# A change to a kernel

A Trainium2 kernel in Tile. Each change is traced through the code before it is run; then its result is given, and at the end why.

## The inputs

From the reference program:

~~~python
D_MODEL = 2048
BATCH = 1
SEQ = 256
DEPTH = 1
CHUNK = 64
SSD_HEAD_DIM = 64
SSD_INNER = D_MODEL
SSD_HEADS = SSD_INNER // SSD_HEAD_DIM
SSD_GROUPS = 8
SSD_HEADS_PER_GROUP = SSD_HEADS // SSD_GROUPS
SSD_STATE = 128
CONV_WIDTH = 4
XBC_DIM = SSD_INNER + 2 * SSD_GROUPS * SSD_STATE
S5_WIDTH = D_MODEL // 2
S5_GROUP_CH = 16
S5_GROUPS = S5_WIDTH // S5_GROUP_CH
S5_STATE = 64
N_EXPERT_GROUPS = 4
EXPERTS_PER_GROUP = 8
N_EXPERTS = N_EXPERT_GROUPS * EXPERTS_PER_GROUP
TOP_K_INNER = 2
EXPERT_FF = D_MODEL // 4
MOE_BLOCK = 128
IN_SIZES = (SSD_INNER, XBC_DIM, SSD_HEADS, S5_WIDTH, 2 * D_MODEL)
IN_DIM = sum(IN_SIZES)
IN_SPLITS = tuple(int(s) for s in np.cumsum(IN_SIZES)[:-1])
RMS_EPS = 1e-6
kernel_name = "hybrid_ssd_s5_hmoe_block"
~~~

The reference program's inputs, by name, type and shape:

~~~text
x: float32 [1, 256, 2048]
norm_mix_w: float32 [1, 2048]
w_in: float32 [1, 2048, 11296]
conv_w: float32 [1, 4, 4096]
conv_b: float32 [1, 4096]
dt_bias: float32 [1, 32]
a_log: float32 [1, 32]
d_ssd: float32 [1, 32]
norm_ssd_w: float32 [1, 2048]
w_a_up: float32 [1, 2048, 2048]
s5_lambda_re: float32 [1, 64, 64]
s5_lambda_im: float32 [1, 64, 64]
s5_log_dt: float32 [1, 64]
s5_b_re: float32 [1, 64, 64, 16]
s5_b_im: float32 [1, 64, 64, 16]
s5_c_re: float32 [1, 64, 16, 64]
s5_c_im: float32 [1, 64, 16, 64]
s5_d: float32 [1, 1024]
w_glu: float32 [1, 1024, 1024]
w_b_up: float32 [1, 1024, 2048]
gate_b: float32 [1, 4096]
w_out: float32 [1, 2048, 2048]
norm_ffn_w: float32 [1, 2048]
w_route_group: float32 [1, 2048, 4]
b_route_group: float32 [1, 4]
w_route_expert: float32 [1, 2048, 32]
b_route_expert: float32 [1, 32]
w_exp_gate: float32 [1, 32, 2048, 512]
w_exp_up: float32 [1, 32, 2048, 512]
w_exp_down: float32 [1, 32, 512, 2048]
norm_final_w: float32 [2048]
~~~

## The kernel

This version passes the check below. Parts that the changes do not touch are left out, as marked.

~~~python
import math
from collections import deque
import numpy as np
import concourse.bass as bass
import concourse.tile as tile
from concourse import mybir
F32 = mybir.dt.float32
F32R = mybir.dt.float32r
AF = mybir.ActivationFunctionType
ALU = mybir.AluOpType
PSUM = bass.MemoryType.PSUM
DRAM = bass.MemoryType.DRAM
P = 128
T = 256
DM = 2048
KT = DM // P
# ... lines 17 to 25 left out
CW2 = float(np.float32(TWO_PI - CW1) // np.float32(2.0 ** -21) * np.float32(2.0 ** -21))
CW3 = TWO_PI - CW1 - CW2
EPS = 1e-6
TWO_PI_DN = float(np.nextafter(np.float32(TWO_PI), np.float32(0)))
NE = 32
CONST_COLS = {}
def make_consts():
    parts, off = [], 0
    def add(name, a):
        nonlocal off
# ... lines 36 to 40 left out
        parts.append(b)
    p = np.arange(P)
    tri = (p[None, :] >= p[:, None])
    add("ident", np.eye(P))
    add("mask", np.concatenate([tri, np.ones((P, P)), tri], 1))
    add("iota", np.broadcast_to(np.arange(T), (P, T)))
    add("below", p[:, None] < p[None, :])
# ... lines 48 to 52 left out
    return np.concatenate(parts, 1)
# ... lines 54 to 62 left out
def hybrid_block(tc, A, cst_d, out_d, dbg=None, upto="all", cap=64):
    nc = tc.nc
    V, S, PE, SP, G = nc.vector, nc.scalar, nc.tensor, nc.sync, nc.gpsimd
    dbg = dbg or {}
    opened = []
    def dump(name, ap, dst=None):
        if name in dbg:
            SP.dma_start(out=dbg[name] if dst is None else dst(dbg[name]), in_=ap)
    def pool(name, bufs=1, side="left", space=None):
        kw = {"reuse_waits": "tile"} if space is None else {"space": space}
        p = tc.tile_pool(name=name, bufs=bufs, side=side, **kw)
        opened.append(p)
        return p, p.__enter__()
    def close(p):
        opened.remove(p)
        p.__exit__(None, None, None)
    x_d = A["x"][0]
    w_in = A["w_in"][0]
    const_m, const = pool("const", side="right")
    wp_m, wp = pool("wp", side="left")
    ps_m, ps = pool("ps", side="left", space=PSUM)
    dr_m, dr = pool("dr", space=DRAM)
    def psA(shape, name):
        return ps.tile(shape, F32, tag="mm", name=name, bufs=2)
    def psB(shape, name, tag, bufs):
        return ps.tile(shape, F32, tag=tag, name=name, bufs=bufs)
    cst = const.tile([P, CONSTS.shape[1]], F32, name="cst")
    def C(name, rows=P):
        o, n = CONST_COLS[name]
        return cst[:rows, o:o + n]
    ident = C("ident")
    iota = C("iota")
    UW = 4
# ... lines 96 to 102 stand in the diff
    class Stream:
        def __init__(self):
            self.units = []
            self.raw = {}
            self.wh = {}
            self.split = {}
            self.nl = 0
            self.nh = 0
            self.ns = 0
        def load(self):
            if self.nl >= len(self.units):
                return
            u = self.units[self.nl]
            t = wp.tile([P, UW, 512], F32, name="raw", bufs=RAWB)
            SP.dma_start(out=t, in_=u["w"][u["k0"] * P:(u["k0"] + UW) * P, u["c0"]:u["c0"] + 512]
                         .rearrange("(k p) n -> p k n", p=P))
            self.raw[self.nl] = t
            self.nl += 1
        def hi_next(self):
            i, h = divmod(self.nh, 2)
            if i >= len(self.units):
                return
            wh = wp.tile([P, 2, 512], F32R, name="wh", bufs=WHB)
            S.activation(wh, self.raw[i][:, 2 * h:2 * h + 2], AF.Copy)
            self.wh[self.nh] = wh
            self.nh += 1
        def lo_next(self):
            i, h = divmod(self.ns, 2)
            if i >= len(self.units):
                return
            wl = wp.tile([P, 2, 512], F32R, name="wl", bufs=WLB)
            wh = self.wh.pop(self.ns)
            V.tensor_tensor(wl, self.raw[i][:, 2 * h:2 * h + 2], wh.bitcast(F32), op=ALU.subtract)
            self.split[self.ns] = (wh, wl)
            if h == 1:
                del self.raw[i]
            self.ns += 1
    st = Stream()
    def add_block(w, c0, kt, hi, lo, evac, mode="w", before=None):
        for k0 in range(0, kt, UW):
            st.units.append(dict(w=w, c0=c0, k0=k0, first=(k0 == 0), last=(k0 + UW == kt), hi=hi, lo=lo,
                                 evac=evac, mode=mode, before=before if k0 == 0 else None))
    cur = {}
    late = {}
    def mm_half(hh):
        i, h = divmod(hh, 2)
        u = st.units[i]
        if u["first"] and h == 0:
            cur["ps"] = psA([P, 4, T] if u["mode"] == "w" else [P, 2, 512], "acc")
        acc = cur["ps"]
        wh, wl = st.split.pop(hh)
        for k2 in range(2):
# ... lines 155 to 157 left out
            lk = u["last"] and h == 1 and k2 == 1
            if u["mode"] == "w":
                for cb in range(4):
                    cs = slice(cb * P, cb * P + P)
                    PE.matmul(acc[:, cb], wh[:, k2, cs], hi, start=fk and cb % 2 == 0, stop=False,
                              skip_group_check=True)
                    PE.matmul(acc[:, cb], wh[:, k2, cs], lo, start=False, stop=False,
                              skip_group_check=True)
                    PE.matmul(acc[:, cb], wl[:, k2, cs], hi, start=False, stop=lk,
                              skip_group_check=True)
            else:
                for tb in range(2):
                    ts = slice(tb * P, tb * P + P)
                    PE.matmul(acc[:, tb], hi[:, ts], wh[:, k2], start=fk, stop=False)
                    PE.matmul(acc[:, tb], lo[:, ts], wh[:, k2], start=False, stop=False)
                    PE.matmul(acc[:, tb], hi[:, ts], wl[:, k2], start=False, stop=lk)
        return acc if u["last"] and h == 1 else None
    hT_m, hTp = pool("hT", side="left")
    hTh = hTp.tile([P, KT, T], F32R, name="hTh")
    hTl = hTp.tile([P, KT, T], F32R, name="hTl")
    up_m, up = pool("up", side="right")
    s5_m, s5 = pool("s5", side="right")
    init_m, init = pool("init", side="left")
    xt = [init.tile([P, DM], F32, name=f"x{b}", tag=f"x{b}") for b in range(2)]
# ... lines 182 to 186 left out
    wdt = init.tile([P, KT, NH], F32, name="wdt")
    hcol = const.tile([NH, 3], F32, name="hcol")
    SP.dma_start(out=xt[0], in_=x_d[0:P])
    SP.dma_start(out=xt[1], in_=x_d[P:T])
    S.dma_start(out=s5q[:, 0], in_=A["s5_lambda_re"][0].rearrange("(a b) n -> a (b n)", b=2))
    S.dma_start(out=s5q[:, 1], in_=A["s5_lambda_im"][0].rearrange("(a b) n -> a (b n)", b=2))
    S.dma_start(out=s5s[:, 0:2], in_=A["s5_log_dt"][0].rearrange("(a b) -> a b", b=2))
    S.dma_start(out=cst[:, :P], in_=cst_d[:, :P])
    S.dma_start(out=rows[VEC["nmix"]:VEC["nmix"] + 16, 0], in_=A["norm_mix_w"][0].rearrange("(r p) -> r p", p=P))
    for n, src in (("convb", A["conv_b"]), ("nssd", A["norm_ssd_w"]),
                   ("s5d", A["s5_d"]), ("gateb", A["gate_b"]), ("nffn", A["norm_ffn_w"])):
        r = src.shape[-1] // P
        SP.dma_start(out=rows[VEC[n]:VEC[n] + r, 0], in_=src[0].rearrange("(r p) -> r p", p=P))
    SP.dma_start(out=rows[:, 1], in_=A["conv_w"][0].rearrange("k (r p) -> (k r) p", p=P))
    for j, n in enumerate(("dt_bias", "a_log", "d_ssd")):
        G.dma_start(out=hcol[:, j:j + 1], in_=A[n][0].rearrange("(h o) -> h o", o=1))
    def load_rest():
        SP.dma_start(out=wdt, in_=w_in[:, C_DT:C_DT + NH].rearrange("(k p) n -> p k n", p=P))
        SP.dma_start(out=cst[:, P:], in_=cst_d[:, P:])
        for j, (bs, cs) in enumerate((("s5_b_re", "s5_c_re"), ("s5_b_im", "s5_c_im"))):
            SP.dma_start(out=bn[:, j], in_=A[bs][0].rearrange("(a b) n c -> (b n) a c", b=2))
            SP.dma_start(out=cn[:, j], in_=A[cs][0].rearrange("(a b) c n -> (b c) a n", b=8))
    cols = const.tile([P, 2, P], F32, name="cols")
    kcol = const.tile([P, 5], F32, name="kcol")
    for j, v in enumerate((EPS, math.pi / 2, -math.pi / 2, -0.5, -0.25)):
        V.memset(kcol[:, j:j + 1], v)
    k_eps, k_hpi, k_nhpi, k_nhalf, k_nquart = (kcol[:, j:j + 1] for j in range(5))
    ones = const.tile([P, P], F32, name="ones")
    V.memset(ones, 1.0)
# ... lines 216 to 222 left out
    def prep_cols():
        pt = psB([P, 2, P], "ptc", "ssd", 2)
        PE.transpose(pt[:, 0, :NV1], rows[:NV1, 0], ident[:NV1, :NV1])
        PE.transpose(pt[:, 1], rows[:, 1], ident)
# ... lines 227 to 229 left out
    def prep_dch():
        sd = const.tile([NH, 16], F32, name="sd")
        V.tensor_scalar(sd, C("sel", NH), hcol[:, 2:3], None, op0=ALU.mult)
        pt = psB([P, 16], "ptd", "ssd", 2)
        PE.matmul(pt, C("e32", NH), sd, start=True, stop=True)
# ... lines 235 to 243 left out
        V.tensor_tensor(o, a, b, op=op)
    def ts(o, a, s1, s2, op0, op1):
        V.tensor_scalar(o, a, s1, s2, op0=op0, op1=op1)
# ... lines 247 to 265 left out
        S.activation(sn, f, AF.Sin, scale=math.pi)
        S.activation(cs_, f, AF.Abs)
        S.activation(cs_, cs_, AF.Sin, scale=-math.pi, bias=k_hpi[:NGP])
# ... lines 269 to 272 left out
        V.scalar_tensor_tensor(ai, sn, 2.0, cs_, op0=ALU.mult, op1=ALU.mult)
# ... lines 274 to 286 left out
        pt = psB([P, 5, NGP], "pts", "bu", 2)
        for j, src in enumerate((mag, fh, fl, cr, ci)):
# ... lines 289 to 294 left out
    ssq = const.tile([P, 2], F32, name="ssq")
    rr = const.tile([P, 2], F32, name="rr")
    def norm_first():
# ... lines 298 to 315 left out
        for q in range(4):
            for b in range(2):
                pt = psB([P, 4, P], "pth", *(("ssd", 2), ("bu", 2))[n % 2])
                n += 1
                for k in range(4):
                    kk = q * 4 + k
# ... lines 322 to 376 left out
        G.dma_start(out=acs_d, in_=v[:, 7])
        yield 2.2
        pt = psB([P, 5, NH], "ptd2", "ssd", 2)
        i32 = ident[:NH, :NH]
        for j, src in enumerate((v[:, 7, :P], v[:, 0, :P], v[:, 7, P:], dtT[:, :P], dtT[:, P:])):
# ... lines 382 to 461 left out
    def rot_gen():
        def project(ct, jj):
# ... lines 464 to 467 left out
            for c in range(2):
                for j in (2 * jj, 2 * jj + 1):
                    rs = slice(32 * j, 32 * j + 32)
                    PE.matmul(bus[j][:, c], lB[rs, ct, c], uT[rs, ct], start=(c == 0), stop=(c == 1),
                              skip_group_check=True)
# ... lines 473 to 556 left out
    SSD = {"done": 0}
# ... lines 558 to 597 left out
    def cb_gen(half):
# ... lines 599 to 602 left out
        for g in range(5):
            if g < 4:
                pc = psB([P, 3 * P], "pc", "ssd", 2)
# ... lines 606 to 624 left out
    def ssd_gen(g):
        sp = SSD["p"]
        xT = SSD["x", g // 2]
        c2 = 2 * (g % 2)
        hs = slice(4 * g, 4 * g + 4)
        bc = sp.tile([P, 4, T], F32, name="bc")
        src = acs_d[4 * g:4 * g + 4]
        G.dma_start(out=bc.rearrange("p a b -> p (a b)"),
                    in_=bass.AP(tensor=src.tensor, offset=src.offset, ap=[[0, P], [1, 4 * T]]))
# ... lines 634 to 654 left out
        py = psB([P, 2, T], "py", "ssd", 2)
# ... lines 656 to 662 left out
        for e in range(2):
            ct = 2 * g + e
            V.scalar_tensor_tensor(SSD["ys"][:, ct], xT[:, c2 + e], dch[:, ct:ct + 1], py[:, e], op0=ALU.mult, op1=ALU.add)
        SSD["done"] = g + 1
        if g == 7:
            queue("ssd", ya_gen())
        yield 0.8
    for half in range(2):
        add_block(w_in, C_B + 512 * half, KT, hi, lo, ev_bc("Bt", half), before=open_ssd if half == 0 else None)
        add_block(w_in, C_C + 512 * half, KT, hi, lo, ev_bc("Ct", half))
        for j in (2 * half, 2 * half + 1):
            add_block(w_in, C_X + 512 * j, KT, hi, lo, ev_x(j))
    zdone = set()
    def ev_z(j):
        def f(acc):
            ys = SSD["ys"]
            cs = slice(4 * j, 4 * j + 4)
            pl, tag = ((SSD["p"], "Bt"), (SSD["p"], "Ct"), (SSD["yp"], "sz"), (SSD["yp"], "sz"))[j]
            sz = pl.tile([P, 4, T], F32, name="sz", tag=tag)
            S.activation(sz, acc, AF.Silu)
            if j == 0:
                late["sq"] = SSD["yp"].tile([P, T], F32, name="sqacc")
                V.memset(late["sq"], 0.0)
            yield 0.0, 1.0
            while SSD["done"] < 2 * j + 2:
# ... lines 688 to 690 left out
            S.activation(sz, ys[:, cs], AF.Square)
            yield 0.0, 1.0
            for cb in range(4):
                V.tensor_tensor(late["sq"], late["sq"], sz[:, cb], op=ALU.add)
# ... lines 695 to 697 left out
    def ya_gen():
        while 1 not in zdone:
            yield None
        dump("ys", SSD["ys"])
        close(SSD["m"])
        late["ya_m"], p = pool("ya", side="left")
# ... lines 704 to 707 left out
        for j in range(4):
            while j not in zdone:
                yield None
            for ct in range(4 * j, 4 * j + 4):
                S.activation(late["yah"][:, ct], ys[:, ct], AF.Copy, scale=vcol("nssd", ct))
            yield 0.0, 1.6
            for ct in range(4 * j, 4 * j + 4):
                V.scalar_tensor_tensor(late["yal"][:, ct], ys[:, ct], vcol("nssd", ct), late["yah"][:, ct].bitcast(F32),
                                       op0=ALU.mult, op1=ALU.subtract)
            yield 1.5
        yield from rn_gen()
    def rn_gen():
        pr = psB([P, T], "prn", "ssd", 2)
        PE.matmul(pr, ones, late["sq"], start=True, stop=True)
# ... lines 722 to 724 left out
        S.activation(rh, pr, AF.Sqrt, scale=1.0 / DM, bias=k_eps)
        yield 0.0
        V.reciprocal(rh, rh)
        V.tensor_scalar(rh, rh, 0.5, None, op0=ALU.mult)
        yield 1.0
    for j in range(4):
        add_block(w_in, C_Z + 512 * j, KT, hi, lo, ev_z(j))
    def open_gates():
        run_all("ev", "ssd")
        dump("yg", SSD["ys"])
        close(SSD["ys_m"])
        late["ga_m"], late["gp"] = pool("ga", side="right")
        late["ga"] = late["gp"].tile([P, 16, T], F32, name="ga")
    def open_gb():
        run_all("ev")
        close(late["ya_m"])
        late["gb_m"], late["gp"] = pool("gb", side="right")
        late["gb"] = late["gp"].tile([P, 16, T], F32, name="gb")
    def ev_g(n, j):
        def f(acc):
            for cb in range(4):
                ct = 4 * j + cb
                o = ct + (16 if n == "gb" else 0)
                S.activation(late[n][:, ct], acc[:, cb], AF.Tanh, scale=0.5, bias=hgb[:, o:o + 1])
# ... lines 749 to 751 left out
    for j in range(4):
        add_block(w_in, C_GA + 512 * j, KT, hi, lo, ev_g("ga", j), before=open_gates if j == 0 else None)
    def ev_a(j):
        def f(acc):
            g = late["ga"][:, 4 * j:4 * j + 4]
            V.scalar_tensor_tensor(g, g, 1.0, acc, op0=ALU.add, op1=ALU.mult)
            yield 1.15
            V.tensor_tensor(g, g, late["rh"][:, None, :].to_broadcast([P, 4, T]), op=ALU.mult)
            yield 1.15
        return f
    for j in range(4):
        add_block(A["w_a_up"][0], 512 * j, KT, lambda k: late["yah"][:, k], lambda k: late["yal"][:, k], ev_a(j))
    for j in range(4):
        add_block(w_in, C_GB + 512 * j, KT, hi, lo, ev_g("gb", j), before=open_gb if j == 0 else None)
    def need_v():
        run_all("tab", "rot")
        run_all("ev")
        close(hT_m)
        late["mg_m"], p = pool("mg", side="left")
        late["mgh"] = p.tile([P, 16, T], F32R, name="mgh")
        late["mgl"] = p.tile([P, 16, T], F32R, name="mgl")
    def ev_glu(j):
        def f(acc):
            cs = slice(4 * j, 4 * j + 4)
            th = late["gp"].tile([P, 4, T], F32, name="gth")
            S.activation(th, acc, AF.Tanh, scale=0.5)
            yield 0.0
            V.scalar_tensor_tensor(uT[:, cs], th, 1.0, uT[:, cs], op0=ALU.add, op1=ALU.mult)
            yield 1.1
            yh = s5.tile([P, 4, T], F32R, name="yh", tag="s5p", bufs=4)
            yl = s5.tile([P, 4, T], F32R, name="yl", tag="s5p", bufs=4)
            late["y", j] = (yh, yl)
            S.activation(yh, uT[:, cs], AF.Copy, scale=0.25)
            yield 0.0
            V.scalar_tensor_tensor(yl, uT[:, cs], 0.25, yh.bitcast(F32), op0=ALU.mult, op1=ALU.subtract)
            yield 1.1
        return f
    for j in range(2):
        add_block(A["w_glu"][0], 512 * j, 8, lambda k: late["vh"][:, k], lambda k: late["vl"][:, k], ev_glu(j),
                  before=need_v if j == 0 else None)
    def ev_b(j):
        def f(acc):
            cs = slice(4 * j, 4 * j + 4)
            t = late["gb"][:, cs]
            V.scalar_tensor_tensor(t, t, 1.0, acc, op0=ALU.add, op1=ALU.mult)
            yield 1.1
            V.scalar_tensor_tensor(t, t, 0.5, late["ga"][:, cs], op0=ALU.mult, op1=ALU.add)
            yield 1.1
            S.activation(late["mgh"][:, cs], t, AF.Copy)
            yield 0.0
            V.tensor_tensor(late["mgl"][:, cs], t, late["mgh"][:, cs].bitcast(F32), op=ALU.subtract)
            yield 1.1
            if j == 3:
                dump("mg", late["gb"])
        return f
    def need_y():
        run_all("ev")
# ... lines 809 to 814 stand in the diff
        close(late["ga_m"])
        close(s5_m)
        close(up_m)
        late["x1_m"], p = pool("x1p", side="right")
        late["x1"] = p.tile([P, 2, DM], F32, name="x1")
        late["x1p"] = p
        for b in range(2):
            SP.dma_start(out=late["x1"][:, b], in_=x_d[b * P:(b + 1) * P])
        R["wr"] = p.tile([P, KT, 36], F32, name="wr")
        R["br"] = p.tile([P, 36], F32, name="br")
        for o, n, w, b_ in ((0, 4, "w_route_group", "b_route_group"), (4, 32, "w_route_expert", "b_route_expert")):
            G.dma_start(out=R["wr"][:, :, o:o + n], in_=A[w][0].rearrange("(k p) n -> p k n", p=P))
# ... lines 827 to 835 stand in the diff
            s = slice(512 * j, 512 * j + 512)
# ... lines 837 to 844 stand in the diff
    def rt_gen(j):
        x1 = late["x1"]
        if j == 0:
            R["lg"] = psB([P, 2, 36], "lg", "bu", 2)
            nf = VEC["nffn"]
            V.tensor_tensor(R["wr"], R["wr"], cols[:, 0, nf:nf + 16, None].to_broadcast([P, KT, 36]), op=ALU.mult)
        xT = late["x1p"].tile([P, 4, T], F32, name="x1T", bufs=2)
        for b in range(2):
            pt = psB([P, 4, P], "ptr", "ssd", 2)
# ... lines 854 to 861 stand in the diff
                          start=(j == 0 and k == 0 and b == 0), stop=(j == 3 and k == 3), skip_group_check=True)
        yield 0.0
    for j in range(4):
        add_block(A["w_out"][0], 512 * j, KT, lambda k: late["mgh"][:, k], lambda k: late["mgl"][:, k], ev_o(j), mode="x",
                  before=open_out if j == 0 else None)
    Q = {n: deque() for n in ("ev", "prep", "prep2", "ssd", "rt", "tab", "rot")}
    def queue(name, gen):
        Q[name].append(gen)
    def advance(name):
        while Q[name]:
            try:
                c = next(Q[name][0])
                return c if isinstance(c, tuple) else (c or 0.0, 0.0)
            except StopIteration:
                Q[name].popleft()
        return None
# ... lines 878 to 909 stand in the diff
    for _ in range(RAWB):
        st.load()
    load_rest()
    s5_disc()
    for _ in norm_first():
        pass
    queue("prep", prep_dt())
    queue("prep2", prep_s5())
    while st.ns < WLB - 1:
        st.hi_next()
        st.lo_next()
    bud = (0.0, 0.0)
    for hh in range(2 * last_unit):
        i, h = divmod(hh, 2)
        if h == 0:
# ... lines 925 to 935 stand in the diff
        bud = [min(b, 0.0) + n for b, n in zip(bud, BUD)]
        for name in ("ev", "ssd", "rt", "prep", "prep2", "rot", "tab"):
            if min(bud) > (OVER if name in ("ev", "ssd") else 0):
                bud = [b - c for b, c in zip(bud, advance(name) or (0.0, 0.0))]
        if acc is not None:
            while advance("ev") is not None:
                advance("ssd")
            queue("ev", st.units[i]["evac"](acc))
    run_all("ev")
    run_all("rt")
    if upto != "all":
        dump("x1", late["x1"]) if "x1" in late else None
# ... lines 948 to 958 stand in the diff
    S.activation(r2, r2, AF.Sqrt, scale=1.0 / DM, bias=k_eps)
    V.reciprocal(r2, r2)
    L = m2.tile([P, 2, 36], F32, name="L")
    for b in range(2):
        V.scalar_tensor_tensor(L[:, b], R["lg"][:, b], r2[:, b:b + 1], R["br"], op0=ALU.mult, op1=ALU.add)
    def small(shape, name):
        return m2.tile([P, 2] + shape, F32, name=name)
    def bc(ap, shape):
        return ap.to_broadcast([P, 2] + shape)
    def red(o, a, op):
        V.tensor_reduce(o, a, axis=mybir.AxisListType.X, op=op)
    def first_max(vals, n, nm):
# ... lines 971 to 1065 stand in the diff
                kk = 4 * q + k
# ... lines 1067 to 1073 stand in the diff
            PE.transpose(pt[:, b], gw[:, b].rearrange("p e s -> p (e s)"), ident)
        gT = m2.tile([P, 2, P], F32, name="gT", bufs=2)
# ... lines 1076 to 1157 stand in the diff
            def wsrc(n):
                return A[n][0, bass.ds(e, 1)].rearrange("o a b -> (o a) b")
            ws = {}
            for n in ("w_exp_gate", "w_exp_up"):
                ws[n] = ov.tile([P, KT, 512], F32, name="ow" + n[-2:], tag="ow" + n[-2:])
                SP.dma_start(out=ws[n], in_=wsrc(n).rearrange("(k p) n -> p k n", p=P))
            wd = ov.tile([P, 4, DM], F32, name="owd", tag="owup")
            for b in range(2):
                pg2 = pe.tile([P, 512], F32, name="pg")
                pu2 = pe.tile([P, 512], F32, name="pu")
# ... lines 1168 to 1176 stand in the diff
                    PE.transpose(pt[:, k], g2[:, k * P:k * P + P], ident)
                a2 = ov.tile([P, 4, P], F32, name=f"oa{b}")
                V.tensor_copy(a2, pt)
                ws[b] = a2
# ... lines 1181 to 1207 stand in the diff
        "s5_lambda_re", "s5_lambda_im", "s5_log_dt", "s5_b_re", "s5_b_im", "s5_c_re", "s5_c_im", "s5_d",
        "w_glu", "w_b_up", "gate_b", "w_out", "norm_ffn_w", "w_route_group", "b_route_group",
        "w_route_expert", "b_route_expert", "w_exp_gate", "w_exp_up", "w_exp_down", "norm_final_w"]
_OUTS = [((1, T, DM), "float32")]
def kernel(**inputs):
    import concourse.bacc as _bacc
    from concourse.bass_utils import run_bass_kernel_spmd as _run
    nc = _bacc.Bacc("TRN2", target_bir_lowering=False, num_devices=1)
    arrays, A = {}, {}
    def put(name, a):
        arrays[f"in_{name}_dram"] = a
        return nc.dram_tensor(f"in_{name}_dram", a.shape, mybir.dt.from_np(a.dtype), kind="ExternalInput").ap()
    for name in _INS:
        A[name] = put(name, np.ascontiguousarray(inputs[name]))
    cst_d = put("shape_consts", CONSTS)
    shape, dtype = _OUTS[0]
    out_d = nc.dram_tensor("out_0_dram", shape, mybir.dt.from_np(np.dtype(dtype)), kind="ExternalOutput").ap()
    with tile.TileContext(nc) as tc:
        with tc.manual_schedule():
            hybrid_block(tc, A, cst_d, out_d)
    r = _run(nc, [arrays], core_ids=[0])
    return r.results[0]["out_0_dram"]
~~~

## The check

Each version is built for the chip and then run in the instruction-level simulator with its race detector on. The run must end, and the outputs must be finite and agree with the reference within bounds. A version can fail by a data race, a semaphore race, a deadlock, NaN or inf, wrong values, a read of memory that it has not written, or a refusal by the build. The simulator fills memory that was never written with NaN and refuses most reads of bytes that still belong to an earlier tile. Tile gives a tile its slot at its first write; tiles of one tag take their slots in the order in which the code first writes them, while other ready work may be reordered; a deadlock over slots is found when the kernel is built.

## Change 1, to the kernel above

~~~diff
--- before.py
+++ after.py
@@ -96,7 +96,7 @@
     BUD = (1.6, 1.6)
     OVER = -0.6
     EX1 = 10
-    EX2 = 4
+    EX2 = 2
     RAWB = 3
     WHB = 4
     WLB = 4
@@ -809,6 +809,8 @@
     for j in range(4):
         add_block(A["w_b_up"][0], 512 * j, 8, lambda k: late["y", k // 4][0][:, k % 4],
                   lambda k: late["y", k // 4][1][:, k % 4], ev_b(j), before=need_y if j == 0 else None)
+    R = {}
+    ex1_m = ex1 = None
     def open_out():
         run_all("ev")
         close(late["gb_m"])
@@ -827,9 +829,16 @@
             src = A[b_]
             G.dma_start(out=R["br"][:, o:o + n], in_=bass.AP(tensor=src.tensor, offset=src.offset, ap=[[0, P], [1, n]]))
         R["ss"] = p.tile([P, 2, 4], F32, name="rss")
-        R["sqt"] = p.tile([P, 512], F32, name="rsqt")
-        EX["m1"], EX["p1"] = pool("ex1", side="right")
-    R = {}
+        R["prio"] = p.tile([P, 8], F32, name="prio")
+        V.tensor_scalar(R["prio"], iota[:, :8], -1.0, 8.0, op0=ALU.mult, op1=ALU.add)
+        R["iota1"] = p.tile([P, 64], F32, name="iota1")
+        if cap < 64:
+            V.memset(R["iota1"], -5.0)
+        V.tensor_scalar(R["iota1"][:, :cap], iota[:, :cap], 1.0, None, op0=ALU.add)
+        nonlocal ex1_m, ex1
+        ex1_m, ex1 = pool("ex1", side="right")
+        for i in range(EX1):
+            EXF.append(slot_full(ex1, f"ew{i}", keep=i > 0))
     def ev_o(j):
         def f(acc):
             x1 = late["x1"]
@@ -837,8 +846,9 @@
             for b in range(2):
                 V.tensor_tensor(x1[:, b, s], x1[:, b, s], acc[:, b], op=ALU.add)
             yield 1.2
-            for b in range(2):
-                S.activation(R["sqt"], x1[:, b, s], AF.Square, accum_out=R["ss"][:, b, j:j + 1])
+            S.activation(acc[:, 0], x1[:, 0, s], AF.Square, accum_out=R["ss"][:, 0, j:j + 1])
+            V.scalar_tensor_tensor(acc[:, 1], x1[:, 1, s], 1.0, x1[:, 1, s], op0=ALU.mult, op1=ALU.mult,
+                                   accum_out=R["ss"][:, 1, j:j + 1])
             queue("rt", rt_gen(j))
             yield 0.0
         return f
@@ -854,8 +864,13 @@
             for k in range(4):
                 c0 = 512 * j + P * k
                 PE.transpose(pt[:, k], x1[:, b, c0:c0 + P], ident)
-            S.activation(xT[:, :, b * P:b * P + P], pt, AF.Copy)
-        yield 0.0
+            if b == 0:
+                S.activation(xT[:, :, b * P:b * P + P], pt, AF.Copy)
+            else:
+                V.tensor_copy(xT[:, :, b * P:b * P + P], pt)
+        if j == 2:
+            S.activation(ssq[:, 0:1], kcol[:, 0:1], AF.Sqrt)
+        yield 0.6
         for b in range(2):
             for k in range(4):
                 PE.matmul(R["lg"][:, b], xT[:, k, b * P:b * P + P], R["wr"][:, 4 * j + k],
@@ -878,32 +893,48 @@
     def run_all(*names):
         while any([advance(n) is not None for n in names]):
             pass
-    EX = {"n": 0, "t": {}}
-    chunks = []
-    for p in range(NE // 2):
-        for q in range(4):
-            for e in (2 * p, 2 * p + 1):
-                for w in ("w_exp_gate", "w_exp_up"):
-                    chunks.append((w, e, q))
-        for q in range(4):
-            for e in (2 * p, 2 * p + 1):
-                chunks.append(("w_exp_down", e, q))
-    def ex_load():
-        n = EX["n"]
-        if n >= len(chunks) or ("p2" not in EX and n >= EX1):
-            return
-        w, e, q = chunks[n]
-        late_slot = n % (EX1 + EX2) >= EX1
-        src = A[w][0, e]
-        pl, bufs = (EX["p2"], EX2) if late_slot else (EX["p1"], EX1)
-        if w == "w_exp_down":
-            t = pl.tile([P, DM], F32, name="ew", tag="ew", bufs=bufs)
-            SP.dma_start(out=t, in_=src[q * P:(q + 1) * P])
-        else:
-            t = pl.tile([P, 4, 512], F32, name="ew", tag="ew", bufs=bufs)
-            SP.dma_start(out=t, in_=src[q * 512:(q + 1) * 512].rearrange("(k p) n -> p k n", p=P))
-        EX["t"][chunks[n]] = t
-        EX["n"] += 1
+    chunks = [(w, 2 * p + e, q) for p in range(NE // 2) for ws in (("w_exp_gate", "w_exp_up"), ("w_exp_down",))
+              for q in range(4) for w in ws for e in range(2)]
+    EXF = deque()
+    EXT = {}
+    EXN = {"n": 0}
+    def slot_full(pl, tag, keep=True, bufs=1):
+        return lambda: [pl.tile([P, 4, 512], F32, name="ew", tag=tag, bufs=bufs)], keep, 1
+    def slot_half(tag, keep=True):
+        return lambda: [wp.tile([P, 2, 512], F32, name="ewh", tag=tag, bufs=WHB) for _ in range(2)], keep, 2
+    def ex_load(most=99):
+        while most > 0 and EXF and EXN["n"] < len(chunks):
+            n = EXN["n"]
+            w, e, q = chunks[n]
+            slot = EXF.popleft()
+            parts = slot[0]()
+            src = A[w][0, e]
+            src = src[:, q * 512:(q + 1) * 512] if w == "w_exp_down" else src[q * 512:(q + 1) * 512]
+            kn = 4 // len(parts)
+            for i, t in enumerate(parts):
+                SP.dma_start(out=t, in_=src[i * kn * P:(i + 1) * kn * P].rearrange("(k p) n -> p k n", p=P))
+            EXT[chunks[n]] = (parts, kn, slot)
+            EXN["n"] += 1
+            most -= 1
+    def ex_get(w, e, q):
+        parts, kn, _ = EXT[w, e, q]
+        return lambda k: parts[k // kn][:, k % kn]
+    def ex_free(w, e, q):
+        slot = EXT.pop((w, e, q))[2]
+        if slot[1]:
+            EXF.append(slot)
+    freed = {"raw": 0, "wh": 0, "wl": 0}
+    def stream_slots():
+        n = len(st.units)
+        if st.nl == n:
+            while freed["raw"] < RAWB - len(st.raw):
+                EXF.append(slot_full(wp, "raw", keep=False, bufs=RAWB))
+                freed["raw"] += 1
+        for tag, left in (("wh", len(st.wh) + len(st.split)), ("wl", len(st.split))):
+            if min(st.nh, st.ns) == 2 * n:
+                while freed[tag] + 2 <= WHB - left:
+                    EXF.append(slot_half(tag))
+                    freed[tag] += 2
     S5_FROM = 9
     nu = len(st.units)
     last_unit = {"u": 8, "z": 56, "g": 88, "a": 104, "out": nu}.get(upto, nu)
@@ -925,11 +956,11 @@
             st.load()
             if st.units[i]["before"]:
                 st.units[i]["before"]()
-            if "p1" in EX:
-                ex_load()
+            ex_load(1)
         st.hi_next()
         st.lo_next()
         acc = mm_half(hh)
+        stream_slots()
         if i == S5_FROM and h == 0:
             queue("tab", tab_gen())
             queue("rot", rot_gen())
@@ -948,11 +979,8 @@
         for p in list(reversed(opened)):
             close(p)
         return
-    run_all("rt")
     close(late["mg_m"])
-    close(wp_m)
     m2_m, m2 = pool("moe", side="left")
-    EX["m2"], EX["p2"] = pool("ex2", side="left")
     x1 = late["x1"]
     r2 = m2.tile([P, 2], F32, name="r2")
     V.tensor_reduce(r2, R["ss"], axis=mybir.AxisListType.X, op=ALU.add)
@@ -971,95 +999,85 @@
         m = small([1], nm + "m")
         red(m[:, :, 0], vals, ALU.max)
         eq = small([n], nm + "e")
-        V.tensor_tensor(eq, vals, bc(m, [n]), op=ALU.is_equal)
-        V.tensor_tensor(eq, eq, bc(prio[:, None, 8 - n:], [n]), op=ALU.mult)
+        for b in range(2):
+            V.scalar_tensor_tensor(eq[:, b], vals[:, b], m[:, b], R["prio"][:, 8 - n:], op0=ALU.is_equal, op1=ALU.mult)
         pm = small([1], nm + "p")
         red(pm[:, :, 0], eq, ALU.max)
         V.tensor_tensor(eq, eq, bc(pm, [n]), op=ALU.is_equal)
         return m, eq
-    prio = m2.tile([P, 8], F32, name="prio")
-    V.tensor_scalar(prio, iota[:, :8], -1.0, 8.0, op0=ALU.mult, op1=ALU.add)
     lgv = L[:, :, 0:4]
     mg, oh = first_max(lgv, 4, "g")
-    ex = small([4], "rex")
-    V.tensor_tensor(ex, lgv, bc(mg, [4]), op=ALU.subtract)
-    S.activation(ex, ex, AF.Exp)
     le = L[:, :, 4:36].rearrange("p b (g e) -> p b g e", g=4)
     pl_ = m2.tile([P, 2, 4, 8], F32, name="rpl")
     ohb = oh[:, :, :, None].to_broadcast([P, 2, 4, 8])
     V.tensor_tensor(pl_, le, ohb, op=ALU.mult)
     s8 = small([8], "s8")
     V.tensor_reduce(s8, pl_.rearrange("p b g e -> p b e g"), axis=mybir.AxisListType.X, op=ALU.add)
+    ex = small([4], "rex")
+    V.tensor_tensor(ex, lgv, bc(mg, [4]), op=ALU.subtract)
+    S.activation(ex, ex, AF.Exp)
     ma, oh1 = first_max(s8, 8, "a")
     V.scalar_tensor_tensor(s8, oh1, -3.0e38, s8, op0=ALU.mult, op1=ALU.add)
     mb_, oh2 = first_max(s8, 8, "b")
+    a8 = small([8], "a8")
+    V.tensor_tensor(a8, oh1, oh2, op=ALU.add)
+    A32 = m2.tile([P, 2, 4, 8], F32, name="A32")
+    V.tensor_tensor(A32, a8[:, :, None, :].to_broadcast([P, 2, 4, 8]), ohb, op=ALU.mult)
+    A2 = A32.rearrange("p b g e -> p b (g e)")
+    rk = psB([P, 2, NE], "rk", "ssd", 2)
+    rt_ = psB([P, NE], "rt", "ssd", 2)
+    below = C("below")
+    PE.matmul(rk[:, 0], below, A2[:, 0], start=True, stop=False, skip_group_check=True)
+    PE.matmul(rk[:, 1], ones, A2[:, 0], start=False, stop=False, skip_group_check=True)
+    PE.matmul(rk[:, 1], below, A2[:, 1], start=False, stop=True, skip_group_check=True)
+    PE.matmul(rt_, ones, A2[:, 0], start=True, stop=False)
+    PE.matmul(rt_, ones, A2[:, 1], start=False, stop=True)
     e2 = small([1], "re2")
     V.tensor_tensor(e2, mb_, ma, op=ALU.subtract)
     S.activation(e2, e2, AF.Exp)
     pg = small([1], "rpg")
     red(pg[:, :, 0], ex, ALU.add)
-    w1 = small([1], "rw1")
-    V.scalar_tensor_tensor(w1, e2, 1.0, pg, op0=ALU.add, op1=ALU.mult)
-    V.reciprocal(w1, w1)
-    V.tensor_tensor(e2, e2, w1, op=ALU.mult)
-    a8 = small([8], "a8")
-    V.tensor_tensor(a8, oh1, oh2, op=ALU.add)
-    A32 = m2.tile([P, 2, 4, 8], F32, name="A32")
-    V.tensor_tensor(A32, a8[:, :, None, :].to_broadcast([P, 2, 4, 8]), ohb, op=ALU.mult)
-    A2 = A32.rearrange("p b g e -> p b (g e)")
-    rk = psB([P, 3, NE], "rk", "ssd", 2)
-    below = C("below")
-    PE.matmul(rk[:, 0], below, A2[:, 0], start=True, stop=False, skip_group_check=True)
-    PE.matmul(rk[:, 1], ones, A2[:, 0], start=False, stop=False, skip_group_check=True)
-    PE.matmul(rk[:, 1], below, A2[:, 1], start=False, stop=False, skip_group_check=True)
-    PE.matmul(rk[:, 2], ones, A2[:, 0], start=False, stop=False, skip_group_check=True)
-    PE.matmul(rk[:, 2], ones, A2[:, 1], start=False, stop=True, skip_group_check=True)
-    V.tensor_tensor(oh1, oh1, bc(w1, [8]), op=ALU.mult)
-    V.tensor_tensor(oh2, oh2, bc(e2, [8]), op=ALU.mult)
-    V.tensor_tensor(oh1, oh1, oh2, op=ALU.add)
+    slot = m2.tile([P, 2, NE], F32, name="slot")
+    V.scalar_tensor_tensor(slot, rk, 1.0, A2, op0=ALU.add, op1=ALU.mult)
     W32 = m2.tile([P, 2, 4, 8], F32, name="W32")
-    V.tensor_tensor(W32, oh1[:, :, None, :].to_broadcast([P, 2, 4, 8]), ohb, op=ALU.mult)
     W2 = W32.rearrange("p b g e -> p b (g e)")
-    slot = m2.tile([P, 2, NE], F32, name="slot")
-    V.scalar_tensor_tensor(slot, rk[:, 0:2], 1.0, A2, op0=ALU.add, op1=ALU.mult)
-    V.tensor_scalar(slot, slot, -1.0, None, op0=ALU.add)
     wov = m2.tile([P, 2, NE], F32, name="wov")
-    V.scalar_tensor_tensor(wov, slot, float(cap), W2, op0=ALU.is_ge, op1=ALU.mult)
     flag = m2.tile([P, 2], F32, name="flag")
-    V.tensor_reduce(flag[:, 0:1], rk[:, 2], axis=mybir.AxisListType.X, op=ALU.max)
-    V.tensor_scalar(flag[:, 1:2], flag[:, 0:1], float(cap), None, op0=ALU.is_gt)
+    V.tensor_reduce(flag[:, 0:1], rt_, axis=mybir.AxisListType.X, op=ALU.max)
     flagi = m2.tile([P, 1], mybir.dt.int32, name="flagi")
-    V.tensor_copy(flagi, flag[:, 1:2])
-    dump("W", W2)
-    dump("slot", slot)
-    close(ps_m)
-    pe_m, pe = pool("pe", side="left", space=PSUM)
-    for _ in range(EX2):
-        ex_load()
-    while EX["n"] < EX1 + EX2:
-        ex_load()
-    acc = m2.tile([P, 2, DM], F32, name="accx")
+    def weights():
+        w1 = small([1], "rw1")
+        V.scalar_tensor_tensor(w1, e2, 1.0, pg, op0=ALU.add, op1=ALU.mult)
+        V.reciprocal(w1, w1)
+        V.tensor_tensor(e2, e2, w1, op=ALU.mult)
+        V.tensor_tensor(oh1, oh1, bc(w1, [8]), op=ALU.mult)
+        V.tensor_tensor(oh2, oh2, bc(e2, [8]), op=ALU.mult)
+        V.tensor_tensor(oh1, oh1, oh2, op=ALU.add)
+        V.tensor_tensor(W32, oh1[:, :, None, :].to_broadcast([P, 2, 4, 8]), ohb, op=ALU.mult)
+        V.scalar_tensor_tensor(wov, slot, float(cap + 1), W2, op0=ALU.is_ge, op1=ALU.mult)
+        V.tensor_scalar(flag[:, 1:2], flag[:, 0:1], float(cap), None, op0=ALU.is_gt)
+        V.tensor_copy(flagi, flag[:, 1:2])
+        dump("W", W2)
+        dump("slot", slot)
     nfw = cols[:, 0, VEC["nffn"]:VEC["nffn"] + 16]
-    iota64 = iota[:, :64]
-    if cap < 64:
-        it = m2.tile([P, 64], F32, name="it")
-        V.memset(it, -5.0)
-        V.tensor_copy(it[:, :cap], iota[:, :cap])
-        iota64 = it
     GX, XG = {}, {}
+    def xg_buf(n):
+        if n == 0:
+            t = [late["x1p"].tile([P, 8, P], F32, name="xga", tag="x1T", bufs=2) for _ in range(2)]
+            return lambda k, w=1: t[k // 8][:, k % 8:k % 8 + w]
+        t = ex1.tile([P, KT, P], F32, name="xgb", tag="ew0")
+        return lambda k, w=1: t[:, k:k + w]
     def sel_gen(p):
-        gx = m2.tile([P, 2, 2, 64], F32, name="gx", bufs=1)
+        gx = m2.tile([P, 2, 2, 64], F32, name="gx", bufs=2)
         gw = m2.tile([P, 2, 2, 64], F32, name="gw", bufs=2)
         for b in range(2):
             for e in range(2):
-                sl = slot[:, b, 2 * p + e:2 * p + e + 1]
-                V.tensor_scalar(gx[:, b, e], iota64, sl, r2[:, b:b + 1], op0=ALU.is_equal, op1=ALU.mult)
-                V.tensor_scalar(gw[:, b, e], iota64, sl, W2[:, b, 2 * p + e:2 * p + e + 1],
+                V.tensor_scalar(gx[:, b, e], R["iota1"], slot[:, b, 2 * p + e:2 * p + e + 1], r2[:, b:b + 1],
                                 op0=ALU.is_equal, op1=ALU.mult)
-        GX[p] = gw
-        xg = m2.tile([P, KT, P], F32, name="xg", bufs=2)
-        XG[p] = xg
         yield
+        if p < 2:
+            XG[p] = xg_buf(p)
+        xg = XG[p % 2]
         for q in range(4):
             pt = pe.tile([P, 4, P], F32, name="pxg", tag="misc", bufs=2)
             for k in range(4):
@@ -1067,7 +1085,14 @@
                 for b in range(2):
                     PE.matmul(pt[:, k], x1[:, b, kk * P:kk * P + P], gx[:, b].rearrange("p e s -> p (e s)"),
                               start=(k == 0 and b == 0), stop=(b == 1), skip_group_check=True)
-            V.tensor_tensor(xg[:, 4 * q:4 * q + 4], pt, nfw[:, 4 * q:4 * q + 4, None].to_broadcast([P, 4, P]), op=ALU.mult)
+            V.tensor_tensor(xg(4 * q, 4), pt, nfw[:, 4 * q:4 * q + 4, None].to_broadcast([P, 4, P]), op=ALU.mult)
+            if q == 1:
+                if p == 0:
+                    weights()
+                for b in range(2):
+                    for e in range(2):
+                        V.tensor_scalar(gw[:, b, e], R["iota1"], slot[:, b, 2 * p + e:2 * p + e + 1],
+                                        W2[:, b, 2 * p + e:2 * p + e + 1], op0=ALU.is_equal, op1=ALU.mult)
             yield
         pt = pe.tile([P, 2, P], F32, name="pgw", tag="misc", bufs=2)
         for b in range(2):
@@ -1076,82 +1101,111 @@
         S.activation(gT, pt, AF.Copy)
         GX[p] = gT
         yield
-    def comb_gen(p, y):
-        gT = GX.pop(p)
+    ACC = {}
+    def comb(p, n):
         for b in range(2):
-            for n in range(4):
-                s = slice(512 * n, 512 * n + 512)
-                pc = pe.tile([P, 512], F32, name="pcb", tag="misc", bufs=2)
-                PE.matmul(pc, gT[:, b], y[:, s], start=True, stop=True)
-                V.tensor_tensor(acc[:, b, s], (x1 if p == 0 else acc)[:, b, s], pc, op=ALU.add)
-                yield
+            pc = pe.tile([P, 512], F32, name="pcb", tag="pcb", bufs=2)
+            PE.matmul(pc, GX[p][:, b], ACC["y"][:, n], start=True, stop=True)
+            a = ACC[b][:, n]
+            V.tensor_tensor(a, x1[:, b, 512 * n:512 * n + 512] if p == 0 else a, pc, op=ALU.add)
+            if p == NE // 2 - 1:
+                j = 4 * b + n
+                if b == 0:
+                    S.activation(ACC["junk"][:, b], a, AF.Square, accum_out=ACC["ss"][:, b, n:n + 1])
+                else:
+                    V.scalar_tensor_tensor(ACC["junk"][:, b], a, 1.0, a, op0=ALU.mult, op1=ALU.mult,
+                                           accum_out=ACC["ss"][:, b, n:n + 1])
     def step(g):
         if g is not None:
             next(g, None)
-    def drain(g):
-        if g is not None:
-            for _ in g:
-                pass
-    drain(sel_gen(0))
-    comb = None
+    sel0 = sel_gen(0)
+    step(sel0)
+    close(ps_m)
+    pe_m, pe = pool("pe", side="left", space=PSUM)
+    step(sel0)
+    ex2_m, ex2 = pool("ex2", side="left")
+    for i in range(EX2):
+        EXF.append(slot_full(ex2, f"ex{i}"))
+    ex_load()
+    late_comb = []
     for p in range(NE // 2):
-        nxt = sel_gen(p + 1) if p + 1 < NE // 2 else None
-        xg = XG.pop(p)
+        last = p == NE // 2 - 1
+        nxt = sel_gen(p + 1) if not last else None
         pg_ = pe.tile([P, 512], F32, name="pg")
         pu_ = pe.tile([P, 512], F32, name="pu")
-        step(nxt)
+        xg = XG[p % 2]
         for q in range(4):
-            ch = [[EX["t"].pop((w, 2 * p + e, q)) for w in ("w_exp_gate", "w_exp_up")] for e in range(2)]
-            for k in range(4):
-                kk = 4 * q + k
-                for j, o in ((0, pg_), (1, pu_)):
+            if p == 0:
+                step(sel0)
+            step(nxt)
+            for w, o in (("w_exp_gate", pg_), ("w_exp_up", pu_)):
+                ch = [ex_get(w, 2 * p + e, q) for e in range(2)]
+                for k in range(4):
+                    kk = 4 * q + k
                     for e in range(2):
                         es = slice(64 * e, 64 * e + 64)
-                        PE.matmul(o[es], xg[:, kk, es], ch[e][j][:, k], start=(kk == 0), stop=(kk == KT - 1))
-                if q < 2:
-                    step(comb)
-            for _ in range(4):
+                        PE.matmul(o[es], xg(kk)[:, 0, es], ch[e](k), start=(kk == 0), stop=(kk == KT - 1))
+                for e in range(2):
+                    ex_free(w, 2 * p + e, q)
                 ex_load()
-            if q >= 2:
-                step(nxt)
-        drain(comb)
+                if late_comb:
+                    comb(*late_comb.pop(0))
+        step(sel0)
         sg = m2.tile([P, 512], F32, name="sg")
         S.activation(sg, pg_, AF.Silu)
         V.tensor_tensor(sg, sg, pu_, op=ALU.mult)
-        drain(nxt)
+        step(nxt)
+        step(nxt)
+        if p == 0:
+            for b in range(2):
+                ACC[b] = wp.tile([P, 4, 512], F32, name="accx", tag="raw", bufs=RAWB)
+            ACC["y"] = wp.tile([P, 4, 512], F32, name="y", tag="raw", bufs=RAWB)
+        if last:
+            fw = [s_ for s_ in EXF if s_[2] == 1][:1] + [s_ for s_ in EXF if s_[2] == 2][:2]
+            wrow = fw[0][0]()[0][0:1]
+            wf = fw[1][0]()
+            ACC["junk"] = fw[2][0]()[0]
+            ACC["ss"] = m2.tile([P, 2, 4], F32, name="fss")
+            G.dma_start(out=wrow, in_=A["norm_final_w"].rearrange("(o k n) -> o k n", o=1, k=4))
+            S.activation(rr[:, 0:1], kcol[:, 0:1], AF.Sqrt)
         pt = pe.tile([P, 4, P], F32, name="pat", tag="misc", bufs=2)
         for k in range(4):
             PE.transpose(pt[:, k], sg[:, k * P:k * P + P], ident)
         aT = m2.tile([P, 4, P], F32, name="aT")
         S.activation(aT, pt, AF.Copy)
-        pd = pe.tile([P, 4, 512], F32, name="pd")
-        y = m2.tile([P, DM], F32, name="y")
-        for k in range(4):
-            ch = [EX["t"].pop(("w_exp_down", 2 * p + e, k)) for e in range(2)]
-            for n in range(4):
+        for n in range(4):
+            pd = pe.tile([P, 512], F32, name="pd", bufs=2)
+            ch = [ex_get("w_exp_down", 2 * p + e, n) for e in range(2)]
+            for k in range(4):
                 for e in range(2):
                     es = slice(64 * e, 64 * e + 64)
-                    PE.matmul(pd[es, n], aT[:, k, es], ch[e][:, 512 * n:512 * n + 512], start=(k == 0), stop=(k == 3))
-                if k == 3:
-                    S.activation(y[:, 512 * n:512 * n + 512], pd[:, n], AF.Copy)
-            for _ in range(2):
-                ex_load()
-        comb = comb_gen(p, y)
-    drain(comb)
-    close(EX["m2"])
-    close(EX["m1"])
+                    PE.matmul(pd[es], aT[:, k, es], ch[e](k), start=(k == 0), stop=(k == 3))
+            for e in range(2):
+                ex_free("w_exp_down", 2 * p + e, n)
+            ex_load()
+            S.activation(ACC["y"][:, n], pd, AF.Copy)
+            late_comb.append((p, n))
+            if n > 0:
+                comb(*late_comb.pop(0))
+            if last and n < 2:
+                for m in (2 * n, 2 * n + 1):
+                    pt = pe.tile([P, 512], F32, name="pwf", tag="misc", bufs=2)
+                    PE.matmul(pt, ones[0:1], wrow[:, m], start=True, stop=True)
+                    S.activation(wf[m // 2][:, m % 2], pt, AF.Copy)
+    while late_comb:
+        comb(*late_comb.pop(0))
+    close(ex2_m)
+    close(ex1_m)
     over = nc.values_load(flagi[0:1, 0:1], min_val=0, max_val=1)
     ov_m, ov = pool("ov", side="right")
     with tc.If(over > 0):
-        xs = ov.tile([P, 2, DM], F32, name="xs")
         hT = ov.tile([P, KT, T], F32, name="oh")
         for b in range(2):
-            V.tensor_scalar(xs[:, b], x1[:, b], r2[:, b:b + 1], None, op0=ALU.mult)
             for q in range(4):
                 pt = pe.tile([P, 4, P], F32, name="poh", tag="misc", bufs=2)
                 for k in range(4):
                     kk = 4 * q + k
-                    PE.transpose(pt[:, k], xs[:, b, kk * P:kk * P + P], ident)
+                    PE.transpose(pt[:, k], x1[:, b, kk * P:kk * P + P], ident)
                 V.tensor_tensor(hT[:, 4 * q:4 * q + 4, b * P:b * P + P], pt,
                                 nfw[:, 4 * q:4 * q + 4, None].to_broadcast([P, 4, P]), op=ALU.mult)
         with tc.For_i(0, NE, 1) as e:
@@ -1168,9 +1222,9 @@
                 for o, n in ((pg2, "w_exp_gate"), (pu2, "w_exp_up")):
                     for k in range(KT):
                         PE.matmul(o, hT[:, k, b * P:b * P + P], ws[n][:, k], start=(k == 0), stop=(k == KT - 1))
-                g2 = ov.tile([P, 512], F32, name="og", bufs=2)
-                S.activation(g2, pg2, AF.Silu)
-                V.tensor_tensor(g2, g2, pu2, op=ALU.mult)
+                g2 = m2.tile([P, 512], F32, name="og", tag="sg")
+                S.activation(g2, pg2, AF.Silu, scale=r2[:, b:b + 1])
+                V.scalar_tensor_tensor(g2, pu2, r2[:, b:b + 1], g2, op0=ALU.mult, op1=ALU.mult)
                 V.tensor_scalar(g2, g2, wov[:, b, 0:1], None, op0=ALU.mult)
                 pt = pe.tile([P, 4, P], F32, name="pat", tag="misc", bufs=2)
                 for k in range(4):
@@ -1181,27 +1235,25 @@
             SP.dma_start(out=wd, in_=wsrc("w_exp_down").rearrange("(k p) n -> p k n", p=P))
             for b in range(2):
                 for n in range(4):
-                    pc = pe.tile([P, 512], F32, name="pcb", tag="misc", bufs=2)
+                    pc = pe.tile([P, 512], F32, name="pcb", tag="pcb", bufs=2)
                     for k in range(4):
                         PE.matmul(pc, ws[b][:, k], wd[:, k, 512 * n:512 * n + 512], start=(k == 0), stop=(k == 3))
-                    V.tensor_tensor(acc[:, b, 512 * n:512 * n + 512], acc[:, b, 512 * n:512 * n + 512], pc, op=ALU.add)
-            sh = ov.tile([P, 2, NE], F32, name="osh")
+                    V.tensor_tensor(ACC[b][:, n], ACC[b][:, n], pc, op=ALU.add)
+            sh = m2.tile([P, 2, NE], F32, name="osh", tag="rpl")
             V.tensor_copy(sh[:, :, :NE - 1], wov[:, :, 1:])
             V.tensor_copy(wov[:, :, :NE - 1], sh[:, :, :NE - 1])
-    wrow = m2.tile([1, DM], F32, name="wrow", tag="xg", bufs=2)
-    SP.dma_start(out=wrow, in_=A["norm_final_w"].rearrange("(o n) -> o n", o=1))
-    wf = m2.tile([P, DM], F32, name="wf", tag="y")
-    for n in range(4):
-        pt = pe.tile([P, 512], F32, name="pwf", tag="misc", bufs=2)
-        PE.matmul(pt, ones[0:1], wrow[:, 512 * n:512 * n + 512], start=True, stop=True)
-        S.activation(wf[:, 512 * n:512 * n + 512], pt, AF.Copy)
+        for b in range(2):
+            for n in range(4):
+                V.scalar_tensor_tensor(ACC["junk"][:, 1], ACC[b][:, n], 1.0, ACC[b][:, n], op0=ALU.mult, op1=ALU.mult,
+                                       accum_out=ACC["ss"][:, b, n:n + 1])
+    V.tensor_reduce(rr, ACC["ss"], axis=mybir.AxisListType.X, op=ALU.add)
+    S.activation(rr, rr, AF.Sqrt, scale=1.0 / DM, bias=k_eps)
+    V.reciprocal(rr, rr)
     for b in range(2):
-        sq = m2.tile([P, DM], F32, name="fsq", tag="xg", bufs=2)
-        S.activation(sq, acc[:, b], AF.Square, accum_out=ssq[:, b:b + 1])
-        S.activation(rr[:, b:b + 1], ssq[:, b:b + 1], AF.Sqrt, scale=1.0 / DM, bias=k_eps)
-        V.reciprocal(rr[:, b:b + 1], rr[:, b:b + 1])
-        V.scalar_tensor_tensor(acc[:, b], acc[:, b], rr[:, b:b + 1], wf, op0=ALU.mult, op1=ALU.mult)
-        SP.dma_start(out=out_d[0, b * P:(b + 1) * P], in_=acc[:, b])
+        for n in range(4):
+            o = ACC[b][:, n]
+            V.scalar_tensor_tensor(o, o, rr[:, b:b + 1], wf[n // 2][:, n % 2], op0=ALU.mult, op1=ALU.mult)
+            SP.dma_start(out=out_d[0, b * P:(b + 1) * P, 512 * n:512 * n + 512], in_=o)
     for p in list(reversed(opened)):
         close(p)
 _INS = ["x", "norm_mix_w", "w_in", "conv_w", "conv_b", "dt_bias", "a_log", "d_ssd", "norm_ssd_w", "w_a_up",
~~~

### Trace

1. Hunks in order.
- `EX2` goes from 4 to 2.
- `R` and `ex1_m`/`ex1` are defined before `open_out`. It now writes `prio` and `iota1`, opens `ex1`, and queues ten slots `ew0`..`ew9`, with `ew0` single-use. `rsqt` is gone.
- `ev_o` writes its squares into PSUM `acc`, b=0 on ScalarE and b=1 on VectorE.
- `rt_gen` splits its evacuation over two engines and adds a `Sqrt` on `ssq`.
- The chunk order changes. Slots come from the deque `EXF`, fed by `ex1`, `ex2`, and `raw`/`wh`/`wl` of `wp`, which stays open.
- Routing uses slots plus one, `rk` and `rt_` are separate, and `weights()` is deferred.
- `XG` lives in tags `x1T` and `ew0`. `ACC` and `y` live in `raw`.
- `pe` has pg, pu, misc×2, pcb×2 and pd×2.
- The overflow branch scales by `r2` at the activation and takes tags `sg` and `rpl`.
- The final norm uses `ACC["ss"]`, `wf` and `junk` from free slots.

2. Names. `nonlocal ex1_m, ex1` precedes every use of them in `open_out`, and both are bound in `hybrid_block` above it. `EXF` and `slot_full` are defined before the main loop runs `before()`. `weights()` closes over `e2`, `pg`, `oh1`, `oh2`, `slot` and `flag`; the main loop binds `pg_`, `pu_`, `e`, `w`, `m`, and `slot` in `ex_load` is local. None is overwritten.

3. `ev_o`. `acc` is [P,2,512] fp32, one bank per b. ScalarE writes bank 0 and VectorE bank 1, after `V.tensor_tensor` read both. Fp32 writes to PSUM are legal for both engines, as the Trainium skill's PSUM page states. The VectorE inputs are both SBUF `x1` slices on the same partitions, so there is no second PSUM input. `accum_out` on `scalar_tensor_tensor` is meant as a sum over the row; the Trainium skill does not say how that builder forms it. `R["ss"]` receives all eight columns.

4. Slot hand-over from the stream. With n units, `ns = hh + 4` after `lo_next`. Raw slots are queued as raws empty: at hh=2n-5 `st.raw` is empty and the third is queued. Halves need `min(nh, ns) == 2n`. At hh=2n-4 `split` holds 3, and 0+2 <= 1 fails. At 2n-3 it holds 2, so one `wh` and one `wl` pair are queued. At 2n-1 it holds 0, so the second pairs follow. `EXF` order is ew0-9, raw×3, wh, wl, wh, wl, ex0, ex1: 19 slots for chunks 0..18. Each new tile waits for the earlier tile in its slot, whose readers are already issued.

5. Ring. Consumption order (q, then gate e0,e1, up e0,e1, then down n by e) equals the new `chunks` order. ew0 and the three raws are not returned, leaving 15. For chunk c >= 19 the index is (c-19)%15: 0-8 ew1..ew9, 9-12 halves, 13-14 ex. Can `ex_get` miss a key? Middle trip p=5 starts at chunk 120, and chunks up to 134 are loaded. In this trip each gate/up step frees two and loads two, so no lookup misses.

6. Last trip: does `fw` hold one full and two half slots? Down chunks are 376..383, indices 12,13,14,0..4. Free are 5..11: ew6..ew9, then wh, wl, wh. So `fw[0]` is full, and `fw[1]`, `fw[2]` are halves. All 384 chunks are loaded by then, so leaving them in `EXF` does no harm. `wrow` is [1,4,512]. `wf` is two [P,2,512] tiles, filled for m=0..3 while n<2. `junk` is the first `wl` tile; its second part is never written, hence takes no slot.

7. Generators. sel0 steps: gx; q0 after `pe` opens; q1 (with `weights`), q2, q3, pgw inside p=0. At each q the matmuls read kk=4q..4q+3, and the sel0 step in front has written at least that far. For nxt: gx at q=0, q0..q2 at q=1..3, then two more steps give q3 and pgw. Six yields are all met, and `GX[p+1]` exists before trip p+1. `gw` reads `W2` only after `weights()`. `gx`, `gw` and `gT` each have two buffers for two live tiles.

8. `xgb` in `ew0` is first written at p=0, q=1. Its former tile, chunk 0, was read by the q=0 gate matmuls, issued earlier; sizes are 8 KiB each. `xga` takes two 4 KiB `x1T` slots. Later trips rewrite the same tiles under tracked dependences.

9. `raw`: chunks 10..12 are among gate/up of p=0, all issued before `y` and two `ACC` tiles claim the three slots. comb(p,3) is issued at q=0 of the next trip, before `y[:,3]` is rewritten. comb(15,n) squares each block after its last add; the final `while late_comb` handles n=3.

10. Numbers. `slot=(rk+1)*A2` is 0 for unrouted tokens and `iota1` starts at 1, so zero never matches. Overflow is `slot >= cap+1`, the same set as rank >= cap. `rk[:,0]` with start clears the bank, and `rk[:,1]` with start=False then overwrites and accumulates. `rt_` is the token total. Down chunks are now column blocks: rows k by ch[e](k), with start k==0 and stop k==3. Halves split rows by 256 with `kn=2`, which matches `k // kn`.

11. Space. PSUM `pe`: 1+1+2+2+2 = 8 banks. `close(ps_m)` follows the reads of `rk` and `rt_`. SBUF in the out phase: the `rsqt` 2048 bytes leave, and 32+256 arrive. In the expert phase the left side is wp 56 KiB + moe about 12.5 + ex2 16 = 84.5 KiB, below the out phase's 56+32 = 88 with the same right side. In the overflow branch `ov` is 16+32+32+4 = 84 KiB, with ex1 and ex2 closed. This is smaller in total.

12. Overflow branch: hT unscaled, then silu(r·g)·(r·u)·wov, algebraically the old value. `pu2` is the only PSUM tensor input. `osh` and `rpl` are both 256 bytes, and `og` and `sg` 2 KiB. `junk` and `ss` are rewritten after the sums, and `rr` is reduced outside the branch, so both paths have written `ss`.

13. Weighing. No fault was followed to an end. The riskiest new access is the reuse of free slots for `wrow`, `wf` and `junk`; the FIFO count of step 6 together with `[s_ for s_ in EXF if s_[2] == 2][:2]` closes it. Residual doubt lies in `accum_out` on `scalar_tensor_tensor` and the unwritten `wl` part. The forecast is that the version passes.

Verdict before the run: it passes the check (chance of passing: 80 in 100).

### Result

The version passed the check.

## Why change 1 passed

A near version deadlocked:

~~~text
DeadlockException: Deadlock detected!
Tile gx_9704 (needed by I-9706, InstTensorScalarPtr from kernel.py::1075) is waiting for a slot of tag 'gx' (without tag= or offset=, a tile's tag is its name) of pool 'moe' (bufs=1); all of that tag's slots are held by gx_9632.
Tile ew_9761 (needed by I-9762, InstDMACopy from kernel.py::915) is waiting for a slot of tag 'ew4' of pool 'ex1' (bufs=1); all of that tag's slots are held by ew_9054.
If the tiles on a line above must be live at the same time, raise bufs= for their tag or give some of them another tag.
  line 1277, in kernel: with tile.TileContext(nc) as tc:
~~~

From that version to this one:

~~~diff
--- before.py
+++ after.py
@@ -1069,5 +1069,5 @@
         return lambda k, w=1: t[:, k:k + w]
     def sel_gen(p):
-        gx = m2.tile([P, 2, 2, 64], F32, name="gx", bufs=1)
+        gx = m2.tile([P, 2, 2, 64], F32, name="gx", bufs=2)
         gw = m2.tile([P, 2, 2, 64], F32, name="gw", bufs=2)
         for b in range(2):
~~~

The place most easily broken is the overlap of two selection generators in the first expert pair. `step(sel0)` writes the first `gx` before the loop and again resumes to issue q0. At p=0, q=0 the loop runs `step(sel0)` (q1) and then `step(nxt)`, whose first act is to write `gx` for pair 1. The matmuls of `sel0` for q2 and q3 still read the first `gx`, and they stand later in the code. Two tiles of tag `gx` are therefore live together, and `gx = m2.tile([P, 2, 2, 64], F32, name="gx", bufs=2)` gives each a slot.

With `bufs=1` the build reported exactly this: `gx_9704`, needed by I-9706, a `TensorScalarPtr`, waits while `gx_9632` holds the only slot. The release needs `sel0`'s q3 matmuls, which `manual_schedule` keeps on PE behind pair 1's q0 matmuls, and those read the waiting `gx`, so it never comes. The second line, `ew_9761` waiting for `ew4` held by `ew_9054`, is likely a consequence: the expert matmuls that would free that weight tile come behind the stalled write.

The deciding rule comes from the code and the message: a tag needs as many slots as tiles that are live at once in code order, where an old tile's last reader stands behind work that needs the new tile, here in PE's order fixed by `manual_schedule`. Later trips are easier, since pair p's generator has finished before pair p+1's begins. The near version gave no program.

On a chip. No chip run of this version is shown, and a pass in the simulator leaves that open.

The trace in hindsight. Step 7 decided it: it counts the steps of both generators and gives `gx` "two buffers for two live tiles", the very line the near version lacked. Step 13 ranks another access, the reuse of free slots, as riskiest.

Step 4 is false in one count: "at hh=2n-5 `st.raw` is empty". `lo_next` handles half hh+3, so the last half, 2n-1, is split at hh=2n-4, and only then is the last raw deleted. The slot order is unchanged, because the first `wh` pair is queued at 2n-3.

The pass settles the doubts about `accum_out` on `scalar_tensor_tensor` and the unwritten `wl` tile for the simulator only.

To carry over. When generators that write tiles of one tag are interleaved under `manual_schedule`, step them by hand through the first trip and check that the tag's `bufs` covers every tile whose later readers come after the next tile's first write, and that next tile too.
